# Conditioned transformer encoder block with two attention branches and routed experts

A Trainium2 kernel in raw Bass, and a series of changes to it. Each change is traced through the code, then its result is given.

The kernel runs one encoder block: normalisation and conditioning, two attention branches, an output projection, and a mixture of experts in which each expert takes `CAP` tokens. The sync queue streams weights through a ring of slots, the Tensor engine writes matmuls and transposes into the eight banks of `ps`, and the Vector and Scalar engines carry the results to SBUF. For each expert the Tensor engine gathers tokens with one-hot matrices, runs the gate, up and down matmuls, and spreads the result back over `NT` token tiles. The Vector engine adds each tile into `xs`. Counting semaphores written by hand order the engines; `s_cbout` counts one memset and then every add of an expert's result into `xs`.

## The inputs

The reference program's inputs, by name, type and shape:

~~~text
x: float32 [1, 512, 1024]
c: float32 [1, 1024]
w_ada: float32 [1, 1024, 6144]
b_ada: float32 [1, 6144]
norm1_g: float32 [1, 1024]
w_in: float32 [1, 1024, 4352]
q_norm_g: float32 [1, 64]
k_norm_g: float32 [1, 64]
na_rpb: float32 [1, 8, 15, 31]
w_branch_na: float32 [1, 512, 1024]
w_branch_gqa: float32 [1, 512, 1024]
w_out: float32 [1, 1024, 1024]
norm2_g: float32 [1, 1024]
w_router: float32 [1, 1024, 16]
w_exp_gate: float32 [1, 16, 1024, 2048]
w_exp_up: float32 [1, 16, 1024, 2048]
w_exp_down: float32 [1, 16, 2048, 1024]
final_g: float32 [1024]
~~~

## The kernel

This version passes the check below. Parts that the changes do not touch are left out, as marked.

~~~python
import concourse.bass as bass
from concourse import mybir
from contextlib import ExitStack
def encoder_block(nc, x, c, w_ada, b_ada, norm1_g, w_in, q_norm_g, k_norm_g, na_rpb, w_branch_na, w_branch_gqa,
                  w_out, norm2_g, w_router, w_exp_gate, w_exp_up, w_exp_down, final_g, consts, out):
    f32 = mybir.dt.float32
    ALU = mybir.AluOpType
    ACT = mybir.ActivationFunctionType
    X = mybir.AxisListType.X
    P = 128
    T, D = x.shape[1], x.shape[2]
    COLS = 64
    ROWS = T // COLS
    NT = T // P
    KD = D // P
    H, HD = 8, 64
    NH = H * HD
    E = w_router.shape[1]
    F = w_exp_gate.shape[2]
    CAP = 2 * T // E
    EPS = 1e-6
    QS = HD ** -0.5
    B = 512
    TILE = 4096
    RING = 6
    FRONT_SLOTS = 3
    N_FRONT = 13
    slot_of = lambda m: m % FRONT_SLOTS if m < 12 else 3
    uses_of = lambda m: m // FRONT_SLOTS + 1 if m < 12 else 1
    FRONT_USES = [sum(slot_of(m) == s for m in range(N_FRONT)) for s in range(RING)]
    ET = 12
    E_ORDER = [4, 5, 0, 1, 2, 3]
    eslot = lambda i: E_ORDER[i % RING]
    NADA = 12
    B_X = 0
    B_NA = B_X + KD
    B_YN = B_NA + 2 * 16
    B_K = B_YN + 4
    B_Q = B_K + 1
    B_GQ = B_Q + 4
    B_YG = B_GQ + 2 * 16
    B_X2 = B_YG + 4
    B_AFF = B_X2 + KD
    B_SLOT = B_AFF + 1
    N_BATCH = B_SLOT + 1
    G_Q, G_K, G_V, G_KV, G_QG, G_GATE = 0, 4, 8, 12, 16, 20
    N_PROJ = 36
# ... lines 48 to 50 left out
    NAJ = [(1, 64, 256, 0, 3, 0), (2, 192, 256, 128, 3, 0), (3, 320, 192, 256, 2, 2), (0, 0, 256, 0, 2, 1)]
    ctx = ExitStack()
    with ctx:
        def sb(name, shape):
            return ctx.enter_context(nc.sbuf_tensor(name, shape, f32))
        def sem(name):
            return ctx.enter_context(nc.semaphore(name))
# ... lines 58 to 75 left out
        aff = sb("aff", [P, NT, E])
        slots = sb("slots", [P, NT, E + 1])
        ones = sb("ones", [P, P])
        nhalf = sb("nhalf", [P, 8])
# ... lines 80 to 120 left out
        actT = ef[:, 2048:3072].rearrange("p (f s) -> p f s", f=16)
        ysb = ef[:, 3072:3584]
        xin = ef[:, 3584:4096]
        vf = vy[:, :, :].rearrange("p j n -> p (j n)")
        xinT = vf[:, 0:512].rearrange("p (k s) -> p k s", k=KD)
        pick = vf[:, 512:768].rearrange("p (j s) -> p j s", j=NT)
        give = vf[:, 768:1280].rearrange("p (j s) -> p j s", j=NT)
        giveT = vf[:, 1280:1792]
        ps = ctx.enter_context(nc.psum_tensor("ps", [P, 8, B], f32))
        s_const, s_x, s_vec, s_rpb, s_small, s_fing = map(sem, ("const_in", "x_in", "vec_in", "rpb_in", "small_in", "fing_in"))
        s_adab = sem("adab_in")
        s_w = [sem(f"w_in{s}") for s in range(RING)]
        s_ada = [sem(f"ada_in{s}") for s in range(2)]
        s_wused = sem("w_used")
        s_adaused = sem("ada_used")
        s_ones = sem("ones_ready")
        s_xh = sem("xh_ready")
        s_tdone = sem("t_done")
        s_tout = [sem("t_out_dve"), sem("t_out_act")]
        s_vecT, s_ct, s_adasb, s_colps, s_cols, s_bcps, s_bc, s_ht = map(sem, (
            "vec_t", "c_silu", "ada_sb", "col_ps", "cols_ready", "bc_ps", "bc_ready", "ht_ready"))
        s_proj, s_projout = sem("proj_done"), sem("proj_out")
        s_biasr, s_bm, s_z = sem("bias_ready"), sem("bm_ready"), sem("pads_zero")
        s_s, s_sadd, s_nmax, s_p, s_av, s_y = map(sem, ("scores", "scores_biased", "neg_max", "probs", "av", "y_out"))
        s_rope, s_gain = sem("rope_out"), sem("gains_ready")
        s_sg, s_br, s_brout, s_op, s_opout, s_xh2 = map(sem, (
            "sigmoid", "branch", "merged", "outproj", "x2_ready", "xh2_ready"))
        s_log, s_nm2, s_ex, s_aff, s_slot = map(sem, ("logits", "logits_shift", "logits_exp", "aff_ready", "slots_ready"))
        s_dve = sem("dve_chain")
        s_colrow = sem("col_row")
        s_ss, s_rstd, s_nhalf = sem("mean_square"), sem("rstd"), sem("nhalf_ready")
        s_pick, s_gath, s_give, s_xin, s_xt, s_xinT, s_giveT = map(sem, (
            "pick_ready", "gathered", "give_t", "xin_ready", "xin_t", "xin_t_out", "give_t_out"))
        s_silu, s_act, s_at, s_actT, s_ysb, s_cb, s_cbout = map(sem, (
            "silu_done", "act_ready", "act_t", "act_t_out", "y_ready", "combined",
            "added"))
        s_fin, s_out = sem("final"), sem("stored")
        block = ctx.enter_context(nc.Block())
        x_rows = x[0].rearrange("(r j c) d -> r c j d", r=ROWS, j=NT)
        @block.sync
        def _(sp):
            sp.dma_start(vecs[0:8, :], c.rearrange("b (k p) -> (b k) p", p=P)).then_inc(s_vec, 16)
            sp.dma_start(vecs[8:16, :], norm1_g.rearrange("b (k p) -> (b k) p", p=P)).then_inc(s_vec, 16)
            sp.dma_start(vecs[16:24, :], norm2_g.rearrange("b (k p) -> (b k) p", p=P)).then_inc(s_vec, 16)
            sp.dma_start(cst[:, :], consts).then_inc(s_const, 16)
            for r in range(ROWS):
                sp.dma_start(xs[r:P:ROWS, :, :], x_rows[r]).then_inc(s_x, 16)
            sp.dma_start(gains[:, 0, :], q_norm_g.partition_broadcast(P)[:, 0, :]).then_inc(s_small, 16)
            sp.dma_start(gains[:, 1, :], k_norm_g.partition_broadcast(P)[:, 0, :]).then_inc(s_small, 16)
            sp.dma_start(wr[:, :, :], w_router.rearrange("(k p) e -> p k e", p=P)).then_inc(s_small, 16)
            w_in_k = w_in.rearrange("(k p) n -> p k n", p=P)
            def front(m, src, dst):
                if m == 1:
                    sp.wait_ge(s_adaused, 3)
                if m == 12:
                    sp.wait_ge(s_s, 32)
                elif m >= FRONT_SLOTS:
                    sp.wait_ge(s_proj, proj_end(m - FRONT_SLOTS))
                sp.dma_start(dst, src).then_inc(s_w[slot_of(m)], 16)
            k8 = lambda m, n: slot(slot_of(m))[:, 0:KD * n].rearrange("p (k n) -> p k n", k=KD)
            for m in range(3):
                front(m, w_in_k[:, :, 512 * m:512 * m + 512], k8(m, 512))
            front(3, w_in_k[:, :, 2048:2304], k8(3, 256))
            front(4, w_in_k[:, :, 1536:2048], k8(4, 512))
            for g in range(4):
                front(5 + g, w_in_k[:, :, 2304 + 512 * g:2816 + 512 * g], k8(5 + g, 512))
            for m, w in ((9, w_branch_na), (10, w_branch_gqa)):
                front(m, w.rearrange("(k p) n -> p k n", p=P), slot(slot_of(m)).rearrange("p (k n) -> p k n", k=4))
            for h in range(2):
                front(11 + h, w_out.rearrange("(k p) n -> p k n", p=P)[:, :, 512 * h:512 * h + 512], k8(11 + h, 512))
            def expert_tile(e, i):
                if i < 8:
                    g, up, kh = i // 4, i // 2 % 2, i % 2
                    w = (w_exp_up if up else w_exp_gate)[bass.ds(e, 1), 512 * kh:512 * kh + 512, 1024 * g:1024 * g + 1024]
                else:
                    w = w_exp_down[bass.ds(e, 1), 512 * (i - 8):512 * (i - 8) + 512, :]
                sp.dma_start(slot(eslot(i)).rearrange("p (k n) -> p k n", k=4),
                             w.rearrange("a (k p) n -> p (a k) n", p=P)).then_inc(s_w[eslot(i)], 16)
            for i in range(ET):
                if i == 0:
                    sp.wait_ge(s_tdone, B_YG + 4)
                elif i == 2:
                    sp.wait_ge(s_br, 2 * KD)
                elif i == 4:
                    sp.wait_ge(s_op, NT)
                elif i >= RING:
                    sp.wait_ge(s_wused, i - RING + 1)
                expert_tile(0, i)
            with sp.Fori(1, E) as e:
                for i in range(ET):
                    sp.wait_ge(s_wused, e * ET + (i - RING + 1))
                    expert_tile(e, i)
            for j in range(NT):
                sp.wait_ge(s_fin, j + 1)
                for r in range(ROWS):
                    sp.dma_start(out[0].rearrange("(r j c) d -> r c j d", r=ROWS, j=NT)[r][:, j, :],
                                 xs[r:P:ROWS, j, :]).then_inc(s_out, 16)
            sp.wait_ge(s_out, 16 * NT * ROWS)
        @block.gpsimd
        def _(pool):
            nc.gpsimd.memset(ones[:, :], 1.0).then_inc(s_ones, 1)
            nc.gpsimd.memset(nhalf[:, :], -0.5).then_inc(s_nhalf, 1)
            nc.gpsimd.memset(pb[:, :, 0:64], 0.0).then_inc(s_z, 1)
            nc.gpsimd.memset(pb[:, :, 320:384], 0.0).then_inc(s_z, 1)
            for g in range(3):
                pool.dma_start(adab[0:97:32, g, :], b_ada[:, 2048 * g:2048 * g + 2048]
                               .rearrange("a (i n) -> (a i) n", i=4)).then_inc(s_adab, 16)
            n_pow = [0]
            def power(a, n):
                n_pow[0] += 1
                pool.wait_ge(s_ss, n_pow[0])
                nc.gpsimd.tensor_tensor(a, a, nhalf[:, 0:n], ALU.pow).then_inc(s_rstd, 1)
            for m in range(NADA):
# ... lines 234 to 237 left out
                if m == 4:
                    pool.wait_ge(s_tdone, B_X + KD)
                    RW = 47
# ... lines 241 to 275 left out
        def _(act_):
# ... lines 277 to 288 left out
            def proj_out(n):
                act_.wait_ge(s_proj, n + 1)
                src = ps[:, proj_bank(n), :]
                if n < G_K:
                    o = nc.scalar.activation(qk[:, n, :], src, ACT.Copy, scale=QS)
                elif n < G_V:
                    o = copy(qk[:, n, :], src)
                elif n < G_KV:
                    if n == G_V:
                        act_.wait_ge(s_colps, 2)
                    o = copy(vy[:, n - G_V, :], src)
                elif n < G_QG:
                    o = copy(kvg[:, n - G_KV, :], src[:, 0:256])
                elif n < G_GATE:
                    if n == G_QG:
                        act_.wait_ge(s_biasr, 1)
# ... lines 305 to 324 left out
            def pt_out(d):
                base = B_NA if d < 16 else B_GQ - 32
                for i in range(2):
                    n = base + 2 * d + i
                    if n % 2:
                        act_.wait_ge(s_tdone, n + 1)
                        if d:
                            act_.wait_ge(s_av, d)
                        w = P * NAJ[d // 4][4] if d < 16 else T
                        copy(ptb[:, i, 0:w], ps[:, 4 + n % 2, 0:w]).then_inc(s_tout[1], 1)
# ... lines 335 to 385 left out
            if B_SLOT % 2:
                act_.wait_ge(s_tdone, B_SLOT + 1)
                copy(slots[:, :, 0:E], ps[:, 4 + B_SLOT % 2, 0:NT * E].rearrange("p (j e) -> p j e", j=NT)).then_inc(s_tout[1], 1)
            with act_.Fori(0, E) as e:
                act_.wait_ge(s_xt, e + 1)
# ... lines 391 to 398 left out
        def _(dve):
            chain = [0]
            def link(ins):
                chain[0] += 1
                ins.then_inc(s_dve, 1)
                dve.wait_ge(s_dve, chain[0])
            n_pow = [0]
            def mean_square(j, scratch):
                link(nc.vector.tensor_tensor_reduce(out=scratch[:, j, :], in0=xs[:, j, :], in1=xs[:, j, :], scale=1.0 / D,
                                                    scalar=0.0, op0=ALU.mult, op1=ALU.add, accum_out=stat[:, j:j + 1]))
                nc.vector.tensor_scalar(stat[:, 8 + j:9 + j], stat[:, j:j + 1], EPS, None, ALU.add).then_inc(s_ss, 1)
            def rstd_in():
                n_pow[0] += 1
                dve.wait_ge(s_rstd, n_pow[0])
            def normalise(j, dst, ready):
                rstd_in()
                nc.vector.tensor_scalar(dst[:, j, :], xs[:, j, :], stat[:, 8 + j:9 + j], None, ALU.mult).then_inc(ready, 1)
# ... lines 416 to 425 left out
            def ada_rows(g):
                dve.wait_ge(s_adaused, 4 * (g + 1))
                dve.wait_ge(s_adab, 48)
                for i in range(4):
                    q = 32 * i
                    gate = (g == 1 and i < 2) or (g == 2 and i >= 2)
                    dst = grow[q:q + 1, :] if gate else adar[q:q + 1, min(g, 1), :]
                    nc.vector.tensor_tensor(dst, ps[q:q + 1, 6, :], adab[q:q + 1, g, :], ALU.add).then_inc(s_adasb, 1)
# ... lines 434 to 469 left out
            def softmax(d):
                if d < 16:
                    j, k0, w, kb, nb, v = NAJ[d // 4]
                    dve.wait_ge(s_s, 2 * d + 2)
                    dve.wait_ge(s_bm, bm_count(d))
                    if d:
# ... lines 476 to 480 left out
                else:
                    dve.wait_ge(s_s, 2 * d + 2)
                    src = ps[:, 2 * (d % 2):2 * (d % 2) + 2, :]
                nc.vector.tensor_reduce(out=nmax[:, 2 * d:2 * d + 2], in_=src, axis=X, op=ALU.max,
                                        negate=True).then_inc(s_nmax, 1)
            def pt_out(d):
                base = B_NA if d < 16 else B_GQ - 32
                for i in range(2):
                    n = base + 2 * d + i
                    if n % 2 == 0:
                        dve.wait_ge(s_tdone, n + 1)
                        if d:
                            dve.wait_ge(s_av, d)
                        w = P * NAJ[d // 4][4] if d < 16 else T
                        nc.vector.tensor_copy(ptb[:, i, 0:w], ps[:, 4, 0:w]).then_inc(s_tout[0], 1)
# ... lines 496 to 538 left out
                    dve.wait_ge(s_tdone, n + 1)
                    nc.vector.tensor_copy(qt[:, :, P * j:P * j + P],
                                          ps[:, 4, :].rearrange("p (b t) -> p b t", b=4)).then_inc(s_tout[0], 1)
            for d in range(16, 34):
                if d < 32:
                    softmax(d)
                if 17 <= d <= 32:
                    pt_out(d - 1)
                if d >= 18:
                    y_out(d - 2)
            for i in range(4):
                n = B_YG + i
                if n % 2 == 0:
                    dve.wait_ge(s_tdone, n + 1)
                    nc.vector.tensor_copy(ytg[:, i, :], ps[:, 4, :]).then_inc(s_tout[0], 1)
            dve.wait_ge(s_bcps, 1)
            dve.wait_ge(s_bm, bm_count(15))
            nc.vector.tensor_copy(gate1, ps[:, 2:4, :].rearrange("p a n -> p (a n)")).then_inc(s_bc, 1)
            nc.vector.tensor_copy(gate2, ps[:, 7, :]).then_inc(s_bc, 1)
            for b in range(KD):
                q = 2 * (b % 2)
                dve.wait_ge(s_sg, 2 * b + 2)
                dve.wait_ge(s_br, 2 * b + 2)
                link(nc.vector.tensor_tensor(ht[:, b, :], sig[:, b, :], ps[:, q, :], ALU.mult))
                link(nc.vector.tensor_tensor(sig[:, KD + b, :], sig[:, KD + b, :], ps[:, q + 1, :], ALU.mult))
                nc.vector.tensor_tensor(ht[:, b, :], ht[:, b, :], sig[:, KD + b, :], ALU.add).then_inc(s_brout, 1)
            dve.wait_ge(s_brout, KD)
            for j in range(NT):
                q = 2 * (j % 2)
                dve.wait_ge(s_op, j + 1)
                tmp = xh2[:, j, :]
                link(nc.vector.tensor_tensor(tmp, ps[:, q:q + 2, :].rearrange("p a n -> p (a n)"), gate1, ALU.mult))
                nc.vector.tensor_tensor(xs[:, j, :], xs[:, j, :], tmp, ALU.add).then_inc(s_opout, 1)
                dve.wait_ge(s_opout, j + 1)
                mean_square(j, xh2)
                if j:
                    normalise(j - 1, xh2, s_xh2)
            normalise(NT - 1, xh2, s_xh2)
            for k in range(KD):
                n = B_X2 + k
                if n % 2 == 0:
                    dve.wait_ge(s_tdone, n + 1)
                    nc.vector.tensor_scalar(h2t[:, k, :], ps[:, 4, :], a2[:, k:k + 1], s2[:, k:k + 1], ALU.mult,
                                            ALU.add).then_inc(s_tout[0], 1)
            dve.wait_ge(s_log, 1)
            lg = ps[:, 7, 0:NT * E].rearrange("p (j e) -> p j e", j=NT)
            bce = lambda a: a.unsqueeze(2).broadcast_to([P, NT, E])
            link(nc.vector.tensor_reduce(out=stat[:, 48:52], in_=lg, axis=X, op=ALU.max))
            nc.vector.tensor_tensor(aff[:, :, :], lg, bce(stat[:, 48:52]), ALU.subtract).then_inc(s_nm2, 1)
            dve.wait_ge(s_ex, 1)
            link(nc.vector.tensor_reduce(out=stat[:, 52:56], in_=aff[:, :, :], axis=X, op=ALU.add))
            link(nc.vector.reciprocal(stat[:, 56:60], stat[:, 52:56]))
            nc.vector.tensor_tensor(aff[:, :, :], aff[:, :, :], bce(stat[:, 56:60]), ALU.mult).then_inc(s_aff, 1)
            nc.vector.memset(onesr, 1.0)
            nc.vector.memset(slots[:, :, E:E + 1], 0.0).then_inc(s_cbout, 1)
            if B_AFF % 2 == 0:
                dve.wait_ge(s_tdone, B_AFF + 1)
                link(nc.vector.tensor_copy(work.rearrange("e (r c) -> e r c", c=COLS),
                                           ps[0:E, 4, :].rearrange("e (c r) -> e r c", r=ROWS)))
            else:
                dve.wait_ge(s_tout[1], B_AFF // 2 + 1)
            for r in range(CAP // 8):
                link(nc.vector.max(out=top8[:, 8 * r:8 * r + 8], in_=work))
                link(nc.vector.match_replace(out=work, in_to_replace=top8[:, 8 * r:8 * r + 8], in_values=work,
                                             imm_value=-1.0))
            link(nc.vector.tensor_scalar(sel, work, 0.0, None, ALU.is_lt))
            link(nc.vector.tensor_tensor_scan(out=cum, data0=onesr, data1=sel, initial=0.0, op0=ALU.mult, op1=ALU.add))
            nc.vector.tensor_tensor(slot_e.rearrange("e (c r) -> e r c", r=ROWS), cum.rearrange("e (r c) -> e r c", c=COLS),
                                    sel.rearrange("e (r c) -> e r c", c=COLS), ALU.mult).then_inc(s_slot, 1)
            if B_SLOT % 2 == 0:
                dve.wait_ge(s_tdone, B_SLOT + 1)
                nc.vector.tensor_copy(slots[:, :, 0:E], ps[:, 4, 0:NT * E].rearrange("p (j e) -> p j e", j=NT)).then_inc(s_tout[0], 1)
                dve.wait_ge(s_tout[0], B_SLOT // 2 + 1)
            else:
                dve.wait_ge(s_tout[1], B_SLOT // 2 + 1)
            def one_hots(e, waits=True):
                for j in range(NT):
                    sc, af = slots[:, j, bass.ds(e, 1)], aff[:, j, bass.ds(e, 1)]
                    nc.vector.tensor_scalar(pick[:, j, :], iota[:, 0:CAP], sc, None, ALU.is_equal)
                    last = nc.vector.tensor_scalar(give[:, j, :], iota, sc, af, ALU.is_equal, ALU.mult)
                last.then_inc(s_pick, 1)
            one_hots(0)
            def expert(e, more):
                dve.wait_ge(s_gath, e + 1)
                nc.vector.tensor_copy(xin, ps[:, 7, :]).then_inc(s_xin, 1)
                dve.wait_ge(s_give, e + 1)
                nc.vector.tensor_copy(giveT, ps[:, 6, :]).then_inc(s_giveT, 1)
                if more:
                    one_hots(e + 1)
                for g in range(2):
                    dve.wait_ge(s_silu, 2 * e + g + 1)
                    dve.wait_ge(s_wused, e * ET + (4 * g + 4))
                    nc.vector.tensor_tensor(act[:, g, :], silu[:, g, :], ps[:, 2 * g + 1, :], ALU.mult).then_inc(s_act, 1)
                for g in range(2):
                    dve.wait_ge(s_at, 2 * e + g + 1)
                    dst = actT[:, 8 * g:8 * g + 8, :].rearrange("p (h b) s -> p b h s", h=2)
                    nc.vector.tensor_copy(dst, ps[:, 5 + g, :].rearrange("p (b h s) -> p b h s", b=4, h=2)).then_inc(s_actT, 1)
                dve.wait_ge(s_wused, e * ET + ET)
                nc.vector.tensor_tensor(ysb, ps[:, 4, :], gate2, ALU.mult).then_inc(s_ysb, 1)
                for j in range(NT):
                    q = 2 * (j % 2)
                    dve.wait_ge(s_cb, 4 * e + j + 1)
                    nc.vector.tensor_tensor(xs[:, j, :], xs[:, j, :], ps[:, q:q + 2, :].rearrange("p a n -> p (a n)"),
                                            ALU.add).then_inc(s_cbout, 1)
            with dve.Fori(0, E - 1) as e:
                expert(e, True)
            expert(E - 1, False)
            dve.wait_ge(s_cbout, NT * E + 1)
            dve.wait_ge(s_fing, 16)
            def final(j):
                rstd_in()
                nc.vector.scalar_tensor_tensor(out=xs[:, j, :], in0=xs[:, j, :], scalar=stat[:, 8 + j:9 + j], in1=fing,
                                               op0=ALU.mult, op1=ALU.mult).then_inc(s_fin, 1)
            for j in range(NT):
                mean_square(j, xh2)
                if j:
                    final(j - 1)
            final(NT - 1)
        @block.tensor
        def _(pe):
            mm = nc.tensor.matmul
            pe.wait_ge(s_vec, 48)
            pe.wait_ge(s_const, 16)
            nc.tensor.transpose(ps[:, 7, 0:24], vecs[:, :], ident[0:24, 0:24]).then_inc(s_vecT, 1)
            def bank_free(n):
                if n >= 2:
                    pe.wait_ge(s_tout[n % 2], n // 2)
            def batches_out(n):
                pe.wait_ge(s_tout[0], (n + 1) // 2)
                pe.wait_ge(s_tout[1], n // 2)
            pe.wait_ge(s_xh, NT)
            for k in range(KD):
                n = B_X + k
                bank_free(n)
                for j in range(NT):
                    last = nc.tensor.transpose(ps[:, 4 + n % 2, P * j:P * j + P], xh[:, j, P * k:P * k + P], ident)
                last.then_inc(s_tdone, 1)
            pe.wait_ge(s_ct, 1)
            pe.wait_ge(s_ones, 1)
            def ada(m):
                g, k2 = m // 4, m % 4
                pe.wait_ge(s_ada[m % 2], 16 * (m // 2 + 1))
                if g and k2 == 0:
                    pe.wait_ge(s_adasb, 4 * g)
                for kk in range(2):
                    k = 2 * k2 + kk
                    for i in range(4):
                        last = mm(ps[32 * i:32 * i + 1, 6, :], cT[:, k:k + 1], ada_slot(m)[:, kk, 512 * i:512 * i + 512],
                                  start=(k == 0), stop=(k == KD - 1), skip_group_check=True)
                last.then_inc(s_adaused, 1)
            n_cols = [0]
            def columns(g, row0, col0):
                for b in range(KD):
                    if b % 4 == 0 and n_cols[0]:
                        pe.wait_ge(s_colrow, n_cols[0])
                    q = 32 * (row0 + b // 4)
                    last = mm(ps[:, 2, col0 + b:col0 + b + 1], adar[q:q + 1, g, P * (b % 4):P * (b % 4) + P],
                              ones[q:q + 1, 0:1], start=True, stop=True)
                    if b == 3:
                        last.then_inc(s_colrow, 1)
                        n_cols[0] += 1
                return last
# ... lines 701 to 706 left out
            def proj(n, k0=0, k1=KD):
# ... lines 708 to 710 left out
                if k0 == 0:
                    pe.wait_ge(s_w[slot_of(m)], 16 * uses_of(m))
                    if n >= G_KV:
                        pe.wait_ge(s_projout, n)
                    elif n >= 4:
                        pe.wait_ge(s_projout, n - 3)
                for k in range(k0, k1):
# ... lines 718 to 739 left out
            def scores(d):
                if d >= 18:
                    pe.wait_ge(s_p, 2 * d - 2)
                elif d >= 2:
                    pe.wait_ge(s_sadd, d - 1)
                for i in range(2):
# ... lines 746 to 749 left out
                    else:
                        j, w = (d - 16) // 4, T
                        q, k = qt[r, d % 4, P * j:P * j + P], kt[r, :]
                    mm(ps[:, 2 * (d % 2) + i, 0:w], q, k, start=True, stop=True).then_inc(s_s, 1)
            def transposes(d):
                base = B_NA if d < 16 else B_GQ - 32
                for i in range(2):
                    u = 2 * d + i
                    n = base + u
                    pe.wait_ge(s_p, u + 1)
                    bank_free(n)
                    nb = NAJ[d // 4][4] if d < 16 else NT
                    for b in range(nb):
                        last = nc.tensor.transpose(ps[:, 4 + n % 2, P * b:P * b + P], pb[:, u % 4, P * b:P * b + P], ident)
                    last.then_inc(s_tdone, 1)
# ... lines 765 to 850 left out
            for h in range(2):
                pe.wait_ge(s_w[slot_of(11 + h)], 16 * uses_of(11 + h))
            for j in range(NT):
                if j >= 2:
                    pe.wait_ge(s_opout, j - 1)
                for h in range(2):
                    w = slot(slot_of(11 + h)).rearrange("p (k n) -> p k n", k=KD)
                    for k in range(KD):
                        last = mm(ps[:, 2 * (j % 2) + h, :], ht[:, k, P * j:P * j + P], w[:, k, :], start=(k == 0),
                                  stop=(k == KD - 1))
                last.then_inc(s_op, 1)
            pe.wait_ge(s_xh2, NT)
            for k in range(KD):
                n = B_X2 + k
                bank_free(n)
                for j in range(NT):
                    last = nc.tensor.transpose(ps[:, 4 + n % 2, P * j:P * j + P], xh2[:, j, P * k:P * k + P], ident)
                last.then_inc(s_tdone, 1)
            batches_out(B_X2 + KD)
            for j in range(NT):
                for k in range(KD):
                    last = mm(ps[:, 7, E * j:E * j + E], h2t[:, k, P * j:P * j + P], wr[:, k, :], start=(k == 0),
                              stop=(k == KD - 1))
            last.then_inc(s_log, 1)
            pe.wait_ge(s_aff, 1)
            bank_free(B_AFF)
            for j in range(NT):
                last = nc.tensor.transpose(ps[0:E, 4 + B_AFF % 2, P * j:P * j + P], aff[:, j, :], ident)
            last.then_inc(s_tdone, 1)
            pe.wait_ge(s_slot, 1)
            bank_free(B_SLOT)
            for j in range(NT):
                last = nc.tensor.transpose(ps[:, 4 + B_SLOT % 2, E * j:E * j + E], slot_e[:, P * j:P * j + P],
                                           ident[0:E, 0:E])
            last.then_inc(s_tdone, 1)
            def tile_in(e, i):
                s = eslot(i)
                pe.wait_ge(s_w[s], e * (16 * ET // RING) + 16 * (FRONT_USES[s] + i // RING + 1))
                return slot(s).rearrange("p (k n) -> p k n", k=4)
            with pe.Fori(0, E) as e:
                pe.wait_ge(s_pick, e + 1)
                for j in range(NT):
                    for h in range(2):
                        last = mm(ps[64 * h:64 * h + 64, 7, :], pick[:, j, :], xh2[:, j, 512 * h:512 * h + 512],
                                  start=(j == 0), stop=(j == NT - 1), skip_group_check=True)
                last.then_inc(s_gath, 1)
                for j in range(NT):
                    last = nc.tensor.transpose(ps[:, 6, P * j:P * j + P], give[:, j, :], ident)
                last.then_inc(s_give, 1)
                pe.wait_ge(s_xin, e + 1)
                for b in range(4):
                    last = nc.tensor.transpose(ps[:, 5, P * b:P * b + P], xin[:, P * b:P * b + P], ident)
                last.then_inc(s_xt, 1)
                pe.wait_ge(s_xinT, (e + 1) * KD)
                pe.wait_ge(s_cbout, e * NT + 1)
                for g in range(2):
                    for up in range(2):
                        for kh in range(2):
                            w = tile_in(e, 4 * g + 2 * up + kh)
                            for kk in range(4):
                                for h in range(2):
                                    last = mm(ps[64 * h:64 * h + 64, 2 * g + up, :], xinT[:, 4 * kh + kk, :],
                                              w[:, kk, 512 * h:512 * h + 512], start=(kh + kk == 0),
                                              stop=(kh + kk == 4), skip_group_check=True)
                            last.then_inc(s_wused, 1)
                for g in range(2):
                    pe.wait_ge(s_act, 2 * e + (g + 1))
                    if g:
                        pe.wait_ge(s_giveT, e + 1)
                    for b in range(4):
                        last = nc.tensor.transpose(ps[:, 5 + g, P * b:P * b + P], act[:, g, P * b:P * b + P], ident)
                    last.then_inc(s_at, 1)
                for i in range(8, 12):
                    if i % 2 == 0:
                        pe.wait_ge(s_actT, 2 * e + (i // 2 - 3))
                    w = tile_in(e, i)
                    for kk in range(4):
                        f = 4 * (i - 8) + kk
                        for h in range(2):
                            last = mm(ps[64 * h:64 * h + 64, 4, :], actT[:, f, :], w[:, kk, 512 * h:512 * h + 512],
                                      start=(f == 0), stop=(f == 15), skip_group_check=True)
                    last.then_inc(s_wused, 1)
                pe.wait_ge(s_ysb, e + 1)
                for j in range(NT):
                    if j >= 2:
                        pe.wait_ge(s_cbout, e * NT + j)
                    for h in range(2):
                        last = mm(ps[:, 2 * (j % 2) + h, :], giveT[64 * h:64 * h + 64, P * j:P * j + P],
                                  ysb[64 * h:64 * h + 64, :], start=True, stop=True)
                    last.then_inc(s_cb, 1)
_INS = ['x', 'c', 'w_ada', 'b_ada', 'norm1_g', 'w_in', 'q_norm_g', 'k_norm_g', 'na_rpb', 'w_branch_na', 'w_branch_gqa',
        'w_out', 'norm2_g', 'w_router', 'w_exp_gate', 'w_exp_up', 'w_exp_down', 'final_g']
_STACKED = {'w_ada', 'w_in', 'w_branch_na', 'w_branch_gqa', 'w_out', 'w_router', 'w_exp_gate', 'w_exp_up', 'w_exp_down'}
def _constants(np):
    cols, rows, hd = 64, 8, 64
    out = np.zeros((128, 4 * 128 + 768), np.float32)
    out[:, 0:128] = np.eye(128)
    out[:, 128:256] = np.arange(128) % 64 + 1
    half = hd // 2
    inv = np.float32(10000.0) ** (-np.arange(0, half, 2, dtype=np.float32) / np.float32(half))
    t = np.arange(cols * rows)
    col, row = (t // rows).astype(np.float32), (t % rows).astype(np.float32)
    ang = np.concatenate([row[:, None] * inv[None], col[:, None] * inv[None]], axis=-1).astype(np.float32)
    for i, f in ((256, np.cos), (384, np.sin)):
        out[:, i:i + 128] = f(ang).reshape(4, 128, half).transpose(1, 0, 2).reshape(128, 128)
    for v, (c0, k0) in enumerate(((16, 8), (0, 0), (48, 40))):
        q = c0 + np.arange(128) // rows
        start = np.clip(q - 8, 0, cols - 16)
        k = k0 + np.arange(256) // rows
        ok = (k[None] >= start[:, None]) & (k[None] < start[:, None] + 16)
        out[:, 512 + 256 * v:768 + 256 * v] = np.where(ok, 0.0, -1e30)
    return out
def kernel(**inputs):
    import numpy as _np
    import concourse.bacc as _bacc
    from concourse import mybir as _mybir
    from concourse.bass_utils import run_bass_kernel_spmd as _run
    nc = _bacc.Bacc("TRN2", target_bir_lowering=False, num_devices=1)
    arrays, args = {}, []
    for name in _INS + ['consts']:
        a = _constants(_np) if name == 'consts' else _np.asarray(inputs[name])
        if name in _STACKED:
            a = a.reshape(a.shape[1:])
        if name == 'na_rpb':
            a = _np.pad(a[0][:, ::-1].transpose(1, 0, 2), ((0, 0), (0, 0), (8, 8)))
        a = _np.ascontiguousarray(a)
        arrays[f"in_{name}"] = a
        args.append(nc.dram_tensor(f"in_{name}", a.shape, _mybir.dt.from_np(a.dtype), kind="ExternalInput").ap())
    out = nc.dram_tensor("out_0", inputs['x'].shape, _mybir.dt.float32, kind="ExternalOutput").ap()
    encoder_block(nc, *args, out)
    r = _run(nc, [arrays], core_ids=[0])
    return r.results[0]["out_0"]
~~~

## The check

Each version is built for the chip and then run in the instruction-level simulator with its race detector on. The run must end, and the outputs must be finite and agree with the reference within bounds. A version can fail by a data race (a PSUM bank conflict among them), a semaphore race, a deadlock, NaN or inf, wrong values, a read of memory that it has not written, or a refusal by the build. The simulator fills memory that was never written with NaN and refuses most reads of bytes that still belong to an earlier tile.

## Change 1, to the kernel above

~~~diff
--- before.py
+++ after.py
@@ -590,7 +590,7 @@
             link(nc.vector.reciprocal(stat[:, 56:60], stat[:, 52:56]))
             nc.vector.tensor_tensor(aff[:, :, :], aff[:, :, :], bce(stat[:, 56:60]), ALU.mult).then_inc(s_aff, 1)
             nc.vector.memset(onesr, 1.0)
-            nc.vector.memset(slots[:, :, E:E + 1], 0.0).then_inc(s_cbout, 1)
+            nc.vector.memset(slots[:, :, E:E + 1], 0.0)
             if B_AFF % 2 == 0:
                 dve.wait_ge(s_tdone, B_AFF + 1)
                 link(nc.vector.tensor_copy(work.rearrange("e (r c) -> e r c", c=COLS),
@@ -643,7 +643,7 @@
             with dve.Fori(0, E - 1) as e:
                 expert(e, True)
             expert(E - 1, False)
-            dve.wait_ge(s_cbout, NT * E + 1)
+            dve.wait_ge(s_cbout, NT * E)
             dve.wait_ge(s_fing, 16)
             def final(j):
                 rstd_in()
~~~

The change removes the `s_cbout` increment from the memset of `slots[:, :, E:E + 1]` and lowers the Vector engine's wait before the final normalisation to `NT * E`, leaving the Tensor engine's waits unchanged. Two things are to be checked: whether every `s_cbout` threshold on the Tensor engine can be reached by increments issued before it, and whether the count `NT * E` covers every add into `xs`.

The Tensor engine waits on `s_cbout` in two lines. In the combine loop `pe.wait_ge(s_cbout, e * NT + j)` now counts adds 0 to `j - 1` of expert `e`, whose matmuls are already issued, so it can be met. Before the gate and up matmuls, `pe.wait_ge(s_cbout, e * NT + 1)` asks for 1 at `e` = 0. With the memset uncounted only the adds into `xs` raise the semaphore, and it stands at 0.

The first add lies in `expert(0)`, behind `dve.wait_ge(s_silu, 2 * e + g + 1)`, whose increments come from lines left out, then `dve.wait_ge(s_wused, e * ET + (4 * g + 4))`, which needs 4, and `dve.wait_ge(s_cb, 4 * e + j + 1)`, which needs 1. The gate and up matmuls raise `s_wused` and the combine matmuls raise `s_cb`; both follow the Tensor engine's wait. The Tensor engine waits for that add, and the add cannot come before the Tensor engine moves.

The adds number `NT` in each of `E - 1` loop trips and `NT` in `expert(E - 1, False)`. The count `NT * E` covers them, but that line is never reached.

Verdict: it deadlocks.

Result: the version deadlocked.

~~~text
DeadlockException: Deadlock detected!
simulate(): machine quiescent with 10 timeline(s) still parked — deadlock:
  Core 0: PE waits for DVE, DVE waits for ACT, ACT waits for PE.
  The program has branches, so an instruction said to be still to come may never run.
  Core 0: PE is stuck at I-3601 (FusedRegOps, just before kernel.py:912): added (Sem172) is 0 and must be >= 1. DVE I-1709 (TensorTensor, kernel.py:641) would add 1, but comes 10 instructions after I-3597, where DVE is stuck; 7 more instructions would add to it.
  Core 0: DVE is stuck at I-3597 (FusedRegOps, just before kernel.py:631): silu_done (Sem166) is 0 and must be >= 1. ACT I-818 (Activation, kernel.py:397) would add 1, but ACT is stuck at it; 1 more instruction would add to it.
[cut]
~~~

## Change 2, to the kernel above

~~~diff
--- before.py
+++ after.py
@@ -590,7 +590,7 @@
             link(nc.vector.reciprocal(stat[:, 56:60], stat[:, 52:56]))
             nc.vector.tensor_tensor(aff[:, :, :], aff[:, :, :], bce(stat[:, 56:60]), ALU.mult).then_inc(s_aff, 1)
             nc.vector.memset(onesr, 1.0)
-            nc.vector.memset(slots[:, :, E:E + 1], 0.0).then_inc(s_cbout, 1)
+            nc.vector.memset(slots[:, :, E:E + 1], 0.0)
             if B_AFF % 2 == 0:
                 dve.wait_ge(s_tdone, B_AFF + 1)
                 link(nc.vector.tensor_copy(work.rearrange("e (r c) -> e r c", c=COLS),
@@ -643,7 +643,7 @@
             with dve.Fori(0, E - 1) as e:
                 expert(e, True)
             expert(E - 1, False)
-            dve.wait_ge(s_cbout, NT * E + 1)
+            dve.wait_ge(s_cbout, NT * E)
             dve.wait_ge(s_fing, 16)
             def final(j):
                 rstd_in()
@@ -902,7 +902,7 @@
                     last = nc.tensor.transpose(ps[:, 5, P * b:P * b + P], xin[:, P * b:P * b + P], ident)
                 last.then_inc(s_xt, 1)
                 pe.wait_ge(s_xinT, (e + 1) * KD)
-                pe.wait_ge(s_cbout, e * NT + 1)
+                pe.wait_ge(s_cbout, e * NT)
                 for g in range(2):
                     for up in range(2):
                         for kh in range(2):
@@ -933,7 +933,7 @@
                 pe.wait_ge(s_ysb, e + 1)
                 for j in range(NT):
                     if j >= 2:
-                        pe.wait_ge(s_cbout, e * NT + j)
+                        pe.wait_ge(s_cbout, e * NT + (j - 1))
                     for h in range(2):
                         last = mm(ps[:, 2 * (j % 2) + h, :], giveT[64 * h:64 * h + 64, P * j:P * j + P],
                                   ysb[64 * h:64 * h + 64, :], start=True, stop=True)
~~~

The change removes the `s_cbout` increment from the `slots` memset and lowers all three waits on that semaphore by one. Two things are to be checked: whether each lowered threshold still stands for the same adds into `xs`, and whether at `e = 0` the last readers of `ps` banks 0 to 3 are finished before the gate and up matmuls write them.

No printed line reads column `E` of `slots`, so nothing needs to wait for the memset itself. The adds into `xs` are now the only increments of `s_cbout`, `NT` = 4 per expert. `pe.wait_ge(s_cbout, e * NT)` counts the 4e adds of earlier experts. In the combine loop the threshold is 4e + 1 at `j` = 2 and 4e + 2 at `j` = 3, which is add `j - 2`, the reader of the bank pair about to be overwritten. `dve.wait_ge(s_cbout, NT * E)` counts every add. All three lines name the same adds as with the memset counted.

At `e` = 0 the first wait asks for 0 and holds nothing back. The last readers of banks 0 to 3 before the experts are the four multiplies by `gate1`, and `link` waits for each to complete. The fourth `s_xh2` increment, from `normalise(NT - 1, xh2, s_xh2)`, comes after them all. The Tensor engine passes `pe.wait_ge(s_xh2, NT)` and from there to the gate matmuls writes only banks 4 to 7, so banks 0 to 3 are free.

Verdict: it passes the check.

Result: the version passed the check.

## Change 3, on top of change 2

~~~diff
--- before.py
+++ after.py
@@ -933,7 +933,7 @@
                 pe.wait_ge(s_ysb, e + 1)
                 for j in range(NT):
                     if j >= 2:
-                        pe.wait_ge(s_cbout, e * NT + (j - 1))
+                        pe.wait_ge(s_cbout, e * NT + j)
                     for h in range(2):
                         last = mm(ps[:, 2 * (j % 2) + h, :], giveT[64 * h:64 * h + 64, P * j:P * j + P],
                                   ysb[64 * h:64 * h + 64, :], start=True, stop=True)
~~~

The change raises the `s_cbout` wait in the Tensor engine's combine loop from `e * NT + (j - 1)` to `e * NT + j`, with the memset still not counted. Two things are to be checked: whether the adds that this threshold counts depend only on matmuls already issued, and whether the threshold ensures that the bank pair of `ps` being overwritten has been read.

The wait runs at `j` = 2 and `j` = 3 and asks for 4e + 2 and 4e + 3. Only adds are counted, so it names adds 0 and 1, then adds 0 to 2, of expert `e`. The newest of these, add `j - 1`, waits for `s_cb` to reach 4e + j. The last matmul of iteration `j - 1` raises it to that value, and that matmul stands before the wait on the Tensor engine. Between the adds the Vector engine has no other wait, so the threshold is reachable.

Iteration 2 writes banks 0 and 1, which add 0 reads; iteration 3 writes banks 2 and 3, which add 1 reads. Each add raises `s_cbout` on completion, and both thresholds include the add concerned and one more. The pair has been read before it is written.

After four adds the semaphore holds 4(e + 1). That meets `pe.wait_ge(s_cbout, e * NT)` in the next trip and, after the last expert, `dve.wait_ge(s_cbout, NT * E)`.

Verdict: it passes the check.

Result: the version passed the check.

## Change 4, to the kernel above

~~~diff
--- before.py
+++ after.py
@@ -902,7 +902,7 @@
                     last = nc.tensor.transpose(ps[:, 5, P * b:P * b + P], xin[:, P * b:P * b + P], ident)
                 last.then_inc(s_xt, 1)
                 pe.wait_ge(s_xinT, (e + 1) * KD)
-                pe.wait_ge(s_cbout, e * NT + 1)
+                pe.wait_ge(s_cbout, e * NT)
                 for g in range(2):
                     for up in range(2):
                         for kh in range(2):
~~~

The change lowers the Tensor engine's `s_cbout` wait before the gate and up matmuls from `e * NT + 1` to `e * NT`, while the memset still increments the semaphore. Two things are to be checked: whether the previous expert's last add has finished reading `ps` banks 2 and 3 before they are rewritten, and whether at `e = 0` banks 0 to 3 are already free.

For `e` of 1 or more the count 4e is made up of the memset and 4e - 1 adds, so this wait alone leaves out add 3 of the previous expert, the reader of banks 2 and 3. Earlier in the same trip stands `pe.wait_ge(s_xin, e + 1)`. That semaphore rises when `nc.vector.tensor_copy(xin, ps[:, 7, :])` of expert `e` completes, and the Vector engine issues this copy after all four adds of expert `e - 1`. The Trainium skill's page "PSUM — Partial Sum Buffer" calls the VectorE queue strict FIFO, so the copy's completion shows that add 3 has read its operands. Banks 2 and 3 are ordered.

At `e` = 0 the wait asks for 0. The last readers of banks 0 to 3 are the multiplies by `gate1`, each completed under `link` before the fourth `s_xh2` increment. `pe.wait_ge(s_xh2, NT)` precedes the expert loop, and the Tensor engine then writes only banks 4 to 7 until the gate matmuls. Those banks are free.

Verdict: it passes the check.

Result: the version passed the check.
